# A change to a kernel

A Trainium2 kernel in raw Bass. Each change is traced through the code before it is run; then its result is given, and at the end why.

## The inputs

From the reference program:

~~~python
D_MODEL = 1024
BATCH = 1
SEQ = 512
DEPTH = 1
DEC_BATCH = 8
DEC_SEQ = 8
PAST_LEN = 4096
PAGE_SIZE = 128
N_META = 16
NORM_EPS = 1e-6
CONV_A_DIM = D_MODEL
CONV_A_W = 3
SSD_INNER = 2 * D_MODEL
SSD_HEADDIM = 64
SSD_HEADS = SSD_INNER // SSD_HEADDIM
SSD_STATE = 128
SSD_GROUPS = 4
SSD_HPG = SSD_HEADS // SSD_GROUPS
SSD_CONV_W = 4
SSD_CONV_DIM = SSD_INNER + 2 * SSD_GROUPS * SSD_STATE
SSD_CHUNK = 128
IN_DIM = 3 * CONV_A_DIM + SSD_INNER + SSD_CONV_DIM + SSD_HEADS + 2 * D_MODEL
PEER_HEADS = 8
N_KEYS = 128
N_EXPERTS = N_KEYS * N_KEYS
PEER_TOPK = 16
PEER_QDIM = 256
PEER_HALF = PEER_QDIM // 2
PEER_BLOCK = 256
kernel_name = 'hybrid_shortconv_ssd_peer_step'
_drawn_inputs = setup_inputs
def setup_inputs(seed: int = 0) -> dict:
    key = jax.random.key(seed)
    ks = jax.random.split(key, 32)
    f32 = jnp.float32
    nrm = lambda k, shape, scale: jax.random.normal(k, shape, f32) * scale
    dt_init = jnp.exp(jax.random.uniform(ks[10], (DEPTH, SSD_HEADS), f32, math.log(1e-3), math.log(1e-1)))
    return {
        'x_prompt': nrm(ks[0], (BATCH, SEQ, D_MODEL), 1.0),
        'x_sample': nrm(ks[1], (DEC_BATCH, DEC_SEQ, D_MODEL), 1.0),
        'state_conv_a': nrm(ks[2], (DEPTH, DEC_BATCH, CONV_A_W - 1, CONV_A_DIM), 1.0),
        'state_conv_ssd': nrm(ks[3], (DEPTH, DEC_BATCH, SSD_CONV_W - 1, SSD_CONV_DIM), 1.0),
        'state_ssm': nrm(ks[4], (DEPTH, DEC_BATCH, SSD_HEADS, SSD_HEADDIM, SSD_STATE), 0.1),
        'meta_tokens': nrm(ks[5], (N_META, D_MODEL), 1.0),
        'norm_mix_w': 1.0 + nrm(ks[6], (DEPTH, D_MODEL), 0.02),
        'w_in': nrm(ks[7], (DEPTH, D_MODEL, IN_DIM), D_MODEL ** -0.5),
        'conv_a_w': nrm(ks[8], (DEPTH, CONV_A_W, CONV_A_DIM), CONV_A_W ** -0.5),
        'w_a_out': nrm(ks[9], (DEPTH, CONV_A_DIM, D_MODEL), CONV_A_DIM ** -0.5),
        'ssd_conv_w': nrm(ks[11], (DEPTH, SSD_CONV_W, SSD_CONV_DIM), SSD_CONV_W ** -0.5),
        'ssd_conv_b': nrm(ks[12], (DEPTH, SSD_CONV_DIM), 0.01),
        'ssd_dt_bias': dt_init + jnp.log(-jnp.expm1(-dt_init)),
        'ssd_a_log': jnp.log(jax.random.uniform(ks[13], (DEPTH, SSD_HEADS), f32, 1.0, 16.0)),
        'ssd_d': 1.0 + nrm(ks[14], (DEPTH, SSD_HEADS), 0.1),
        'ssd_norm_w': 1.0 + nrm(ks[15], (DEPTH, SSD_INNER), 0.02),
        'w_ssd_out': nrm(ks[16], (DEPTH, SSD_INNER, D_MODEL), SSD_INNER ** -0.5),
        'w_o': nrm(ks[17], (DEPTH, D_MODEL, D_MODEL), D_MODEL ** -0.5),
        'norm_ffn_w': 1.0 + nrm(ks[18], (DEPTH, D_MODEL), 0.02),
        'peer_w_q': nrm(ks[19], (DEPTH, D_MODEL, PEER_HEADS * PEER_QDIM), D_MODEL ** -0.5),
        'peer_sub_keys': nrm(ks[20], (DEPTH, PEER_HEADS, 2, N_KEYS, PEER_HALF), PEER_HALF ** -0.5),
        'peer_u': nrm(ks[21], (DEPTH, N_EXPERTS, D_MODEL), D_MODEL ** -0.5),
        'peer_v': nrm(ks[22], (DEPTH, N_EXPERTS, D_MODEL), PEER_HEADS ** -0.5),
        'norm_final_w': 1.0 + nrm(ks[23], (D_MODEL,), 0.02),
    }
def setup_inputs(seed=0):
    import zlib
    import numpy as np
    out = dict(_drawn_inputs(seed))
    spreads = {}
    factors = {'ssd_conv_b': 3.666, 'ssd_norm_w': 8.775, 'norm_final_w': 24.361, 'norm_ffn_w': 12.853}
    for name, (base, spread) in spreads.items():
        noise = np.random.default_rng([zlib.crc32(name.encode()), seed]).standard_normal(out[name].shape)
        drawn = base * np.exp(spread * noise) if base else spread * noise
        out[name] = __import__('jax').numpy.asarray(drawn.astype(out[name].dtype))
    for name, factor in factors.items():
        out[name] = (out[name] * factor).astype(out[name].dtype)
    return out
~~~

## The kernel

This version passes the check below. Parts that the changes do not touch are left out, as marked.

~~~python
from contextlib import ExitStack
import concourse.bass as bass
from concourse import mybir
ALU = mybir.AluOpType
ACT = mybir.ActivationFunctionType
AX = mybir.AxisListType
F32 = mybir.dt.float32
F32R = mybir.dt.float32r
U32 = mybir.dt.uint32
P = 128
D = 1024
KT = D // P
N_META, SEQ = 16, 512
DEC_B, DEC_L = 8, 8
TP = N_META + SEQ
TS = DEC_B * DEC_L
T = TP + TS
HF = T // 2
HP = TP - HF
EPS = 1e-6
HEADS, HEADDIM, STATE = 32, 64, 128
GROUPS, HPG = 4, 8
GW = HPG * HEADDIM
XT = 2 * D // P
CT = XT + 2 * GROUPS
HA, HS = 2, 3
LA = HA + TP + DEC_B * (HA + DEC_L)
LS = HS + TP + DEC_B * (HS + DEC_L)
CHUNKS = [(0, N_META)] + [(N_META + P * c, P) for c in range(SEQ // P)] + [(TP, TS)]
NC = len(CHUNKS)
PH, NKEYS, TOPK = 8, 128, 16
TT = [(t, min(P, T - t)) for t in range(0, T, P)]
TB = 16
NB = T // TB
GI = 8
NG = NKEYS // GI
# ... lines 37 to 62 stand in the diff
    with ExitStack() as ctx:
        def at(name, off, shape, dt=F32):
            n = 4
            for s in shape[1:]:
                n *= s
            assert base + off + n <= end, (name, off + n, end - base)
            return nc.alloc_sbuf_tensor_at(name, shape, dt, offset=base + off)
        def sem(name):
            return ctx.enter_context(nc.semaphore(name))
        TW = 4 * T
        LSB, LAB = ((4 * w + 31) // 32 * 32 for w in (LS, LA))
# ... lines 74 to 81 left out
        ident = const("ident", [P, P])
# ... lines 83 to 87 left out
        ones = const("ones", [P, P])
# ... lines 89 to 93 left out
        news = const("news", [P, CT, 1 + DEC_B, HS])
        R_HT = pos[0]
        R_RING = R_HT + 2 * KT * TW
        R_XS = R_RING + (RAW + 4) * 4 * D
        R1 = R_XS + XT * TW
        R_TMP = R1 + 2 * KT * TW
        R_X = R_TMP + 18400
# ... lines 101 to 108 stand in the diff
        w_hi = at("w_hi", R_RING + RAW * 4 * D, [P, 2, D], F32R)
        w_lo = at("w_lo", R_RING + (RAW + 2) * 4 * D, [P, 2, D], F32R)
        x = at("x", R_X, [P, KT, T])
        xs = at("xs", R_XS, [P, XT, T])
        bc = at("bc", R1, [P, 2 * GROUPS, T])
        tmp = [at(f"tmp{i}", R_TMP + i * TW, [P, T]) for i in range(7)]
        sq, hf, var, inv, nw = tmp[0:2], tmp[2:4], tmp[4], tmp[5], tmp[6]
# ... lines 116 to 119 left out
        def scr(name, shape):
            n = 4
            for s in shape[1:]:
                n *= s
            r = at(name, spos[0], shape)
            spos[0] += (n + 31) // 32 * 32
            return r
        dq = scr("dq", [P, T])
        sp = [at(f"sp{i}", R_C + i * TW, [HEADS, T]) for i in range(4)]
        reset = scr("reset", [HEADS, T])
        dqT = scr("dqT", [P, NC, P])
        NE = NC - 1 + DEC_B
        bde = scr("bde", [HEADS, HEADS, NE])
        dend = scr("dend", [P, HEADS, NE])
        bd = scr("bd", [HEADS, HPG, P])
        wT = scr("wT", [P, HPG, P])
        xdt = scr("xdt", [P, GW])
        xde = scr("xde", [P, GW])
        ysb = scr("ysb", [P, GW])
        state = scr("state", [P, GROUPS, GW])
        bT = scr("bT", [P, P])
        cbm = scr("cbm", [P, P])
        bTm = scr("bTm", [TS, DEC_B, P])
# ... lines 143 to 160 stand in the diff
        def tk(name, shape, dt=F32):
            n = 4
            for s in shape[1:]:
# ... lines 164 to 166 left out
            assert tpos[0] <= R_X
# ... lines 168 to 192 left out
        ps = ctx.enter_context(nc.psum_tensor("ps", [P, 8, 512], F32))
        acc = [ps[:, 0:2, 0:HF], ps[:, 2:4, 0:HF]]
        ssp = ps[:, 4:6, 0:HF]
        S0, S1, S2, S3 = (ps[:, 4 + i, :] for i in range(4))
# ... lines 197 to 199 left out
        s_w = sem("weights_split")
        s_unit = sem("unit_used")
        s_accf = [sem("acc0_read"), sem("acc1_read")]
# ... lines 203 to 208 left out
        s_sq = sem("squares_ready")
        s_ss = sem("squares_summed")
        s_var = sem("variance_ready")
# ... lines 212 to 220 left out
        s_ds = sem("decays_ready")
        s_de = sem("decay_exp_done")
        s_dT = sem("decays_transposed")
        s_dTs = sem("decays_copied")
        s_bd = sem("head_rows_ready")
# ... lines 226 to 230 left out
        s_ysb = sem("chunk_output_ready")
        s_st = sem("chunk_states")
        s_state = sem("state_updated")
        s_yT = sem("output_turned")
        s_y2 = sem("output_merged")
        s_pl = sem("sample_state_loaded")
# ... lines 237 to 250 stand in the diff
        s_n = sem("group_normed_split")
        s_mf = sem("merge_ready")
        s_mhi = sem("merge_hi")
# ... lines 254 to 279 left out
        s_out = sem("states_stored")
        block = ctx.enter_context(nc.Block())
        def halves(a):
            return a.rearrange("p (a t) -> p a t", a=2)
        def pieces(a, line, h):
            tail = line[:, h + TP:].rearrange("p (b r) -> p b r", b=DEC_B)
            return [(a[:, 0, :], line[:, h:h + HF]), (a[:, 1, 0:HP], line[:, h + HF:h + TP]),
                    (a[:, 1, HP:HF].rearrange("p (b r) -> p b r", b=DEC_B), tail[:, :, h:])]
        def sample_view(a):
# ... lines 289 to 296 stand in the diff
        def _(sp_):
            sp_.dma_start(x[:], xT).then_inc(s_x, 16)
            sp_.dma_start(col[:], cols).then_inc(s_in, 16)
# ... lines 300 to 302 left out
            for n in range(RAW):
                sp_.dma_start(raw[:, n, :], units[n]).then_inc(ld[n], 16)
            def stream(n, r):
                sp_.wait_ge(s_w, n - RAW + 1)
                sp_.dma_start(raw[:, r, :], units[bass.ds(n, 1)].rearrange("a p k -> (a p) k")).then_inc(ld[r], 16)
# ... lines 308 to 310 left out
            for n in range(UNITS // RAW * RAW, UNITS):
                sp_.wait_ge(s_w, n - RAW + 1)
                sp_.dma_start(raw[:, n % RAW, :], units[n]).then_inc(ld[n % RAW], 16)
        @block.gpsimd
        def _(pool):
            chain = [0]
            def link(ins):
                chain[0] += 1
                ins.then_inc(s_pc, 1)
                pool.wait_ge(s_pc, chain[0])
# ... lines 321 to 340 left out
            def split_unit(r, s, landed, used, hi_done):
                pool.wait_ge(ld[r], landed)
                if used is not None:
                    pool.wait_ge(s_unit, used)
                pool.sem_inc(s_wbeg, 1)
                pool.tensor_scalar(w_hi[:, s, :], raw[:, r, :], 1.0, 1.0, ALU.mult, ALU.mult).then_inc(s_whi, 1)
                pool.wait_ge(s_whi, hi_done)
                pool.tensor_tensor(w_lo[:, s, :], raw[:, r, :], w_hi[:, s, :].bitcast(F32), ALU.subtract)\
                    .then_inc(s_w, 1)
# ... lines 350 to 353 left out
                    split_unit(r, r % 2, i * 16 + 16, i * RAW + r - 1, i * RAW + r + 1)
            for n in range(UNITS // RAW * RAW, UNITS):
                split_unit(n % RAW, n % 2, 16 * (n // RAW + 1), n - 1, n + 1)
# ... lines 357 to 372 stand in the diff
                for u in range(units_):
                    pe.wait_ge(s_w, n + u + 1)
                    unit(n + u, L, mov_hi, mov_lo, u * KT, u == 0, u == units_ - 1)
            def square_sums(r):
                for k in range(KT):
                    pe.wait_ge(s_sq, KT * r + k + 1)
                    for h in range(2):
                        last = mm(ssp[:, h, :], ones[:], sq[k % 2][:, h * HF:(h + 1) * HF],
                                  start=k == 0, stop=k == KT - 1)
                    last.then_inc(s_ss, 1)
# ... lines 383 to 398 stand in the diff
                for g in range(GROUPS):
                    s = c * GROUPS + g
                    ch = slice(t0, t0 + n)
                    Bg, Cg = bc[:, g, ch], bc[:, GROUPS + g, ch]
                    pe.wait_ge(s_bd, s + 1)
                    if s:
                        pe.wait_ge(s_y2, s)
                        pe.wait_ge(s_state, s)
                    else:
                        pe.wait_ge(s_dTs, NC + 1)
                    for hh in range(2):
                        mm((S1, S2)[hh][0:n, 0:4 * n].rearrange("p (h q) -> p h q", h=4), ones[0:HEADS, 0:n],
                           bd[:, 4 * hh:4 * hh + 4, 0:n], start=True, stop=True)
                    mm(S0[0:n, 0:n], Bg, Cg, start=True, stop=True)
                    pe.transpose(S0[0:n, P:2 * P], Bg, ident[:])
# ... lines 414 to 419 stand in the diff
                                  xdt[0:n, h * HEADDIM:(h + 1) * HEADDIM], start=True, stop=True)
                    if sample:
                        pe.wait_ge(s_pl, 16 * (g + 1))
                        cmf = cm[:].rearrange("p b r -> p (b r)")
                        for b in range(DEC_B):
                            last = mm(S2[0:n, :], cmf[:, b * TS:(b + 1) * TS], prev[:, b, :],
                                      start=b == 0, stop=b == DEC_B - 1)
                    elif c:
                        last = mm(S2[0:n, :], Cg, state[:, g, :], start=True, stop=True)
                    last.then_inc(s_y, 1)
                    if sample:
                        pe.wait_ge(s_ysb, s + 1)
                        for b in range(DEC_B):
                            k = g * DEC_B + b
                            if b >= 2:
                                pe.wait_ge(s_snew, k - 1)
                            mm((S3, S1)[b % 2], bTm[:, b, :], xde[0:n, :], start=True, stop=True)\
# ... lines 437 to 469 stand in the diff
            pe.wait_ge(s_m, KT)
            for j in range(KT):
                tile(U_WO + j, L_WO + j, m_hi, m_lo)
            for k in range(KT):
                pe.wait_ge(s_sq, KT + XT + k + 1)
                for h in range(2):
                    last = mm(ssp[:, h, :], ones[:], sq[k % 2][:, h * HF:(h + 1) * HF],
                              start=k == 0, stop=k == KT - 1)
                last.then_inc(s_ss, 1)
# ... lines 479 to 481 left out
            pe.wait_ge(s_q, N_WQ)
            pe.wait_ge(s_key, 16)
            L0 = U_PEER - L_SHIFT
            def unit_pair(m, half, mov):
                for b in range(2):
                    par = (L0 + b) % 2
                    pe.wait_ge(s_w, U_PEER + b + 1 + m)
                    pe.wait_ge(s_accf[par], (L0 + b) // 2 + half)
                    unit(None, None, mov[0], mov[1], slot=(U_PEER + b) % 2, par=par)
            def scores(tt):
                t0, n = TT[tt]
                for i in range(2 * PH):
                    last = mm(ps[0:n, 4 + i // 4, i % 4 * P:(i % 4 + 1) * P], q[:, i, t0:t0 + n],
                              key_sb[:, i, :], start=True, stop=True)
                last.then_inc(s_sc, 1)
            h_all = (g_hi, g_lo)
            scores(0)
            for tt, (t0, n) in enumerate(TT):
# ... lines 500 to 510 left out
                for i in range(3):
                    last = pe.transpose(S0[:, i * P:i * P + n], pick[0:n, i, :], ident[0:n, 0:n])
                last.then_inc(s_pkT, 1)
            def gates(b, par, first):
# ... lines 515 to 517 left out
                for j in range(TB):
                    last = mm(ps[:, 4 + j // 4, j % 4 * P:(j % 4 + 1) * P], oh_g[:, par, j, :],
                              oh_2[:, par, j, :], start=True, stop=True)
                last.then_inc(s_gm, 1)
# ... lines 522 to 541 left out
            for k in range(KT):
                pe.wait_ge(s_sq, 2 * KT + XT + k + 1)
                for h in range(2):
                    last = mm(ssp[:, h, :], ones[:], sq[k % 2][:, h * HF:(h + 1) * HF],
                              start=k == 0, stop=k == KT - 1)
                last.then_inc(s_ss, 1)
        @block.scalar
        def _(act):
            chain = [0]
            def link(ins):
                chain[0] += 1
                ins.then_inc(s_ac, 1)
                act.wait_ge(s_ac, chain[0])
            def squares(q0):
                for k in range(KT):
                    if k >= 2:
                        act.wait_ge(s_ss, q0 + k - 1)
                    act.activation(sq[k % 2][:], x[:, k, :], ACT.Square).then_inc(s_sq, 1)
            def hi_parts(r, out):
                for k in range(KT):
                    act.wait_ge(s_hf, r * KT + k + 1)
                    act.activation(out[:, k, :], hf[k % 2][:], ACT.Copy).then_inc(s_hhi, 1)
            act.wait_ge(s_x, 16)
            squares(0)
            act.wait_ge(s_var, 1)
# ... lines 567 to 569 left out
            act.wait_ge(s_unit, 1)
            act.activation(halves(sp[0][:]), acc[0][0:HEADS], ACT.Identity, bias=hd[:, 0:1])
            act.activation(halves(sp[1][:]), acc[0][0:HEADS], ACT.Abs, bias=hd[:, 0:1]).then_inc(s_accf[0], 1)
            act.wait_ge(s_accf[0], 1)
            act.activation(sp[2][:], sp[1][:], ACT.Exp, scale=-1.0).then_inc(s_spe, 1)
            act.activation(hd[:, 2:3], hd[:, 1:2], ACT.Exp).then_inc(s_spe, 1)
            act.wait_ge(s_sp, 1)
            act.activation(dq[64:96, :], dq[0:32, :], ACT.Exp).then_inc(s_de, 1)
            act.activation(sp[3][:], sp[2][:], ACT.Exp).then_inc(s_de, 1)
            for j in range(CT + 1):
                if j < CT:
# ... lines 581 to 587 left out
                    act.wait_ge(s_unit, n + 1)
                    ps_ = pieces(acc[n % 2], line, HS)
                    act.activation(ps_[0][1], ps_[0][0], ACT.Copy)
                    act.activation(ps_[1][1], ps_[1][0], ACT.Copy)
                    act.activation(ps_[2][1], ps_[2][0], ACT.Copy).then_inc(s_accf[n % 2], 1)
                if j:
                    i = j - 1
                    act.wait_ge(s_cv, i + 1)
                    cv = cv_s[i % 2]
                    dst = xs[:, i, :] if i < XT else bc[:, i - XT, :]
# ... lines 598 to 609 stand in the diff
                    s = c * GROUPS + g
                    if sample:
                        if g:
                            act.wait_ge(s_snew, DEC_B * g)
                            act.dma_start(ssm_s[:, g - 1], prev[:]).then_inc(s_po, 16)
                            act.wait_ge(s_po, 16 * g)
                        act.dma_start(prev[:], ssm_in[:, g]).then_inc(s_pl, 16)
# ... lines 617 to 671 stand in the diff
                    act.wait_ge(s_nf, j + 1)
                    act.activation(n_hi[:, j, :], hf[j % 2][:], ACT.Copy).then_inc(s_nhi, 1)
            for j in range(KT):
                act.wait_ge(s_mf, j + 1)
                act.activation(m_hi[:, j, :], ma[:, j, :], ACT.Copy).then_inc(s_mhi, 1)
# ... lines 677 to 679 left out
            act.wait_ge(s_var, 2 + GROUPS)
# ... lines 681 to 684 left out
            for j in range(N_WQ):
                n, L = U_WQ + j, U_WQ - L_SHIFT + j
                act.wait_ge(s_unit, n + 1)
                link(act.activation(halves(q[:, j, :]), acc[L % 2], ACT.Copy))
                act.sem_inc(s_accf[L % 2], 1)
                act.sem_inc(s_q, 1)
            L0 = U_PEER - L_SHIFT
            def gelu(m, half, b, first=False):
                par = (L0 + b) % 2
                if not first:
                    act.wait_ge(s_as[b], half * 16)
                act.wait_ge(s_unit, U_PEER + 1 + m)
                act.activation(halves(ge[b][:]), acc[par], ACT.Gelu).then_inc(s_accf[par], 1)
                act.wait_ge(s_accf[par], (L0 + b) // 2 + 1 + half)
# ... lines 699 to 720 left out
            def gates_out(b, par, stored):
                act.wait_ge(s_gm, b + 1)
                if stored is not None:
                    act.wait_ge(s_gs[par], stored)
                act.activation(gt[:, par].rearrange("p i t -> p t i"),
                               ps[:, 4:8, :].rearrange("p a (t i) -> p (a t) i", i=P),
                               ACT.Copy).then_inc(s_gt, 1)
                act.wait_ge(s_gt, b + 1)
                act.dma_start(gate_dram[:, :, bass.ds(b, 1)].rearrange("g p a i t -> p g (a i t)"),
                              gt[:, par].rearrange("p (g i) t -> p g (i t)", g=NG))\
                    .then_inc(s_gs[par], 16)
# ... lines 732 to 752 left out
            def hi_part(g, u, par):
                act.wait_ge(s_pm, g * GI + u + 1)
                act.activation(p_hi[par][:, u, :], abuf[:, u // 4, u % 4, :], ACT.Copy).then_inc(s_phi, 1)
# ... lines 756 to 780 left out
            act.wait_ge(s_var, 3 + GROUPS)
# ... lines 782 to 785 left out
            act.wait_ge(s_out, 48)
# ... lines 787 to 789 left out
        def _(dve):
            chain = [0]
            def link(ins):
                chain[0] += 1
# ... lines 794 to 802 stand in the diff
                link(tt_(nw[:], nw[:], var[:], ALU.mult))
                link(ts_(nw[:], nw[:], -0.5, 1.5, ALU.mult, ALU.add))
                link(tt_(inv[:], inv[:], nw[:], ALU.mult))
            def normed(r, w, out_lo, out_hi):
                for k in range(KT + 1):
                    if k < KT:
                        if k >= 2:
                            dve.wait_ge(s_h, r * KT + k - 1)
                        stt(hf[k % 2][:], x[:, k, :], c_(w, k), inv[:], ALU.mult, ALU.mult).then_inc(s_hf, 1)
# ... lines 812 to 855 left out
            dve.sem_inc(s_ds, 1)
            dve.sem_inc(s_sp, 1)
            for j in range(CT):
                line, cv = line_s[j % 2], cv_s[j % 2]
                W = LS - HS
                dve.wait_ge(s_accf[(U_XBC + j) % 2], (U_XBC + j) // 2 + 1)
# ... lines 862 to 864 left out
                link(stt(cv[:, 0:W], line[:, 1:W + 1], c_("cs", 4 * j + 1), cv[:, 0:W], ALU.mult, ALU.add))
                link(stt(cv[:, 0:W], line[:, 2:W + 2], c_("cs", 4 * j + 2), cv[:, 0:W], ALU.mult, ALU.add))
# ... lines 867 to 872 stand in the diff
                sample = c == NC - 1
                mask = smask[:].rearrange("p b r -> p (b r)") if sample else causal[0:n, 0:n]
                for g in range(GROUPS):
                    s = c * GROUPS + g
                    hs = slice(g * HPG, (g + 1) * HPG)
# ... lines 878 to 886 stand in the diff
                    cq = ps[0:n, 5:7, 0:4 * n].rearrange("p a (h q) -> p a h q", h=4)
                    ck = dqT[0:n, c, g * HPG:(g + 1) * HPG].rearrange("p (a h) -> p a h", a=2)\
                        .unsqueeze(3).to_broadcast([n, 2, 4, n])
                    tt_(seg[0:n, :, 0:n].rearrange("p (a h) q -> p a h q", a=2), cq, ck, ALU.subtract)\
                        .then_inc(s_seg, 1)
                    tt_(cbm[0:n, 0:n], S0[0:n, 0:n], mask, ALU.mult)
                    xg = S3[0:n, :].rearrange("p (h w) -> p h w", h=HPG)
                    tt_(xdt[0:n, :].rearrange("p (h w) -> p h w", h=HPG), xg, per_head(1, HEADDIM), ALU.mult)
                    if sample:
                        tt_(bTm[:], S0[0:n, P:2 * P].unsqueeze(1).to_broadcast([n, DEC_B, P]),
                            rowmask[:].unsqueeze(2).to_broadcast([n, DEC_B, P]), ALU.mult)
                    else:
                        dve.tensor_copy(bT[0:n, :], S0[0:n, P:2 * P])
                    link(tt_(xde[0:n, :].rearrange("p (h w) -> p h w", h=HPG), xg, per_head(3, HEADDIM), ALU.mult))
# ... lines 901 to 906 stand in the diff
                                 S2[0:n, :].rearrange("p (h w) -> p h w", h=HPG), per_head(2, HEADDIM), ALU.mult))
                        tt_(ysb[0:n, :], ysb[0:n, :], S1[0:n, :], ALU.add).then_inc(s_ysb, 1)
                    else:
                        dve.tensor_copy(ysb[0:n, :], S1[0:n, :]).then_inc(s_ysb, 1)
                    def decay(e):
                        return dend[:, hs, e:e + 1].to_broadcast([P, HPG, HEADDIM])
                    if sample:
# ... lines 914 to 920 left out
                        dve.sem_inc(s_state, 1)
# ... lines 922 to 932 left out
                    for j in range(4):
                        xj = xs[:, 4 * g + j, t0:t0 + n]
                        last = stt(xj, xj, c_("dd", 4 * g + j), S0[:, j * n:(j + 1) * n], ALU.mult, ALU.add)
                    last.then_inc(s_y2, 1)
# ... lines 937 to 989 stand in the diff
                tt_(ma[:, j, :], ma[:, j, :], mt[j % 2][:], ALU.add).then_inc(s_mf, 1)
                dve.wait_ge(s_mhi, j + 1)
                tt_(m_lo[:, j, :], ma[:, j, :], m_hi[:, j, :].bitcast(F32), ALU.subtract).then_inc(s_m, 1)
            dve.wait_ge(s_xr, 16)
            for j in range(KT):
                L = L_WO + j
                dve.wait_ge(s_unit, U_WO + j + 1)
                link(tt_(halves(x[:, j, :]), halves(x[:, j, :]), acc[L % 2], ALU.add))
                dve.sem_inc(s_accf[L % 2], 1)
                dve.sem_inc(s_x1, 1)
            rsqrt(1.0 / D, 2 * KT + XT, 2 + GROUPS)
            normed(1, "ffn", g_lo, g_hi)
            def top16(vals, idx, src, src2, rows):
                for i in range(rows):
                    last = dve.max(vals[:, i, 0:8], src[:, i, :])
                link(last)
                for i in range(rows):
                    dve.max_index(idx[:, i, 0:8], vals[:, i, 0:8], src[:, i, :])
                    last = dve.match_replace(src2[:, i, :], vals[:, i, 0:8], src[:, i, :], LOWEST)
                link(last)
                for i in range(rows):
                    last = dve.max(vals[:, i, 8:16], src2[:, i, :])
                link(last)
                for i in range(rows):
                    last = dve.max_index(idx[:, i, 8:16], vals[:, i, 8:16], src2[:, i, :])
                link(last)
            for tt, (t0, n) in enumerate(TT):
                dve.wait_ge(s_scs, tt + 1)
                top16(top[0:n], topi[0:n], sc[0:n], sc2[0:n], 2 * PH)
                dve.sem_inc(s_scf, 1)
# ... lines 1020 to 1040 left out
                for i, eq in enumerate((cand, cand2)):
                    e4 = eq[0:n].rearrange("p h (k j) -> p h k j", j=TOPK)
                    tt_(e4, e4, keyf[:, :, i, :].unsqueeze(2).to_broadcast(shape), ALU.mult).then_inc(s_dc, 1)
# ... lines 1044 to 1053 left out
                tt_(pick[0:n, 2, :].rearrange("p (h k) -> p h k", h=PH), best[0:n],
                    sm[0:n, 1, :].unsqueeze(2).to_broadcast([n, PH, TOPK]), ALU.mult).then_inc(s_pk, 1)
            def one_hots(b, par, first, t):
# ... lines 1057 to 1060 left out
                for j in range(TB):
                    last = ts_(oh_g[:, par, j, :], iota[:], pickT[:, 0, t(j, 1)], pickT[:, 2, t(j, 1)],
                               ALU.is_equal, ALU.mult)
                last.then_inc(s_oh, 1)
# ... lines 1065 to 1073 left out
            def group(g, par, add):
                for u in range(GI):
# ... lines 1076 to 1084 left out
                    tt_(p_lo[par][:, u, :], a, p_hi[par][:, u, :].bitcast(F32), ALU.subtract).then_inc(s_p, 1)
            def add_tile(g, u):
                p_ = (L0 + u) % 2
                dve.wait_ge(s_unit, g * KT + (U_PEER + NKEYS + u + 1))
                tt_(halves(x[:, u, :]), halves(x[:, u, :]), acc[p_], ALU.add).then_inc(s_x2, 1)
                dve.wait_ge(s_x2, g * KT + u + 1)
                dve.sem_inc(s_accf[p_], 1)
# ... lines 1092 to 1103 left out
def inputs_of(x_prompt, x_sample, state_conv_a, state_conv_ssd, state_ssm, meta_tokens, norm_mix_w, w_in,
# ... lines 1105 to 1107 left out
    A = lambda a: np.asarray(a)
    tokens = np.concatenate([A(meta_tokens), A(x_prompt)[0], A(x_sample).reshape(TS, D)], 0)
    xT = np.ascontiguousarray(tokens.reshape(T, KT, P).transpose(2, 1, 0))
    def tiles(w):
        return w.reshape(KT, P, -1, P).transpose(2, 1, 0, 3).reshape(-1, P, D)
    wi = A(w_in)[0]
    o = np.cumsum([0, D, D, D, 2 * D, CT * P, HEADS, D, D])
    aB, aC, aX, z, xbc, dt, ga, gb = (wi[:, o[i]:o[i + 1]] for i in range(8))
    dt_p = np.zeros((D, P), wi.dtype)
    dt_p[:, :HEADS] = dt
    units = np.empty((UNITS, P, D), wi.dtype)
# ... lines 1119 to 1129 stand in the diff
    units[U_WQ:U_PEER] = tiles(A(peer_w_q)[0])
    uu = A(peer_u)[0].reshape(NKEYS, NKEYS, KT, P).transpose(1, 3, 2, 0).reshape(NG, GI, P, D)
    vv = A(peer_v)[0].reshape(NKEYS, NG, GI, KT, P).transpose(1, 3, 0, 2, 4).reshape(NG, KT, P, D)
    e = units[U_PEER:].reshape(2 * NG, GI, P, D)
    e[:NG], e[NG:] = uu, vv
    keys = np.ascontiguousarray(A(peer_sub_keys)[0].transpose(3, 0, 1, 2).reshape(P, 2 * PH, NKEYS))
# ... lines 1136 to 1170 left out
~~~

## The check

Each version is built for the chip and then run in the instruction-level simulator with its race detector on. The run must end, and the outputs must be finite and agree with the reference within bounds. A version can fail by a data race, a semaphore race, a deadlock, NaN or inf, wrong values, a read of memory that it has not written, or a refusal by the build. The simulator fills memory that was never written with NaN and refuses most reads of bytes that still belong to an earlier tile.

## Change 1, to the kernel above

~~~diff
--- before.py
+++ after.py
@@ -37,26 +37,30 @@
 LOWEST = -3.0e38
 M_TOP = 8 * len(TT)
 M_GATE = M_TOP + 2 * NB
-N_DT, N_XBC, N_A, N_AO, N_GB, N_Z, N_SO, N_WO, N_WQ = 1, CT, 3 * KT, 2 * KT, KT, XT, 2 * KT, KT, 2 * KT
+N_DT, N_XBC, N_A, N_Z, N_GB, N_GA, N_AO, N_SO, N_WO, N_WQ = 1, CT, 3 * KT, XT, KT, KT, KT, 2 * KT, KT, 2 * KT
 U_DT = 0
 U_XBC = U_DT + N_DT
 U_A = U_XBC + N_XBC
-U_AO = U_A + N_A
-U_GB = U_AO + N_AO
-U_Z = U_GB + N_GB
-U_SO = U_Z + N_Z
+U_Z = U_A + N_A
+U_GB = U_Z + N_Z
+U_GA = U_GB + N_GB
+U_AO = U_GA + N_GA
+U_SO = U_AO + N_AO
 U_WO = U_SO + N_SO
 U_WQ = U_WO + N_WO
 U_PEER = U_WQ + N_WQ
 UNITS = U_PEER + 2 * NKEYS
+SPILL = U_GA - U_A
 L_WO = U_SO + KT
 L_SHIFT = U_WO - L_WO
+TURN0 = 4
 RAW = 4
 COLS = dict(mix=0, ffn=8, fin=16, ca=24, cs=48, cb=144, sn=168, dd=184)
 NCOLS = 200
 def trunk(nc, xT, units, keys, cols, heads, hist_a, hist_s, ssm_in,
           yT, new_a, new_s, ssm_p, ssm_s):
     gate_dram = nc.dram_tensor("gate_scratch", [NG, P, NB, GI, TB], F32).ap()
+    spill = nc.dram_tensor("parked_tiles", [SPILL, P, T], F32).ap()
     act_dram = nc.dram_tensor("activation_scratch", [NKEYS, P, T], F32).ap()
     base = ((nc.sbuf_base + 63) // 64) * 64
     end = nc.sbuf_usable_end
@@ -101,8 +105,8 @@
         R_MA = R_X + KT * TW
         h_hi = at("h_hi", R_HT, [P, KT, T], F32R)
         h_lo = at("h_lo", R_HT + KT * TW, [P, KT, T], F32R)
-        m_hi = at("m_hi", R_HT, [P, KT, T], F32R)
-        m_lo = at("m_lo", R_HT + KT * TW, [P, KT, T], F32R)
+        m_hi = at("m_hi", R1, [P, KT, T], F32R)
+        m_lo = at("m_lo", R1 + KT * TW, [P, KT, T], F32R)
         g_hi = at("g_hi", R_HT, [P, KT, T], F32R)
         g_lo = at("g_lo", R_HT + KT * TW, [P, KT, T], F32R)
         raw = at("raw", R_RING, [P, RAW, D])
@@ -143,18 +147,18 @@
         cm = scr("cm", [P, DEC_B, TS + DEC_L])
         seg = at("seg", R_C, [P, HPG, P])
         prev = scr("prev", [P, DEC_B, GW])
+        stage = [scr(f"stage{i}", [P, T]) for i in range(2)]
         v_hi = at("v_hi", R1, [P, KT, T], F32R)
         v_lo = at("v_lo", R1 + KT * TW, [P, KT, T], F32R)
         line_a = at("line_a", R_TMP, [P, LA])
         cv_a = at("cv_a", R_TMP + LAB, [P, LA])
-        c_sb = at("c_sb", R_TMP + 2 * LAB, [P, T])
-        v_f = at("v_f", R_TMP + 2 * LAB + TW, [P, T])
-        bra = [at(f"bra{i}", R_TMP + i * TW, [P, T]) for i in range(2)]
-        sga = [at(f"sga{i}", R_TMP + (2 + i) * TW, [P, T]) for i in range(2)]
+        v_f = at("v_f", R_TMP + 2 * LAB, [P, T])
+        cxb = [at("cxb0", R_X + 4 * TW, [P, 3, T]), at("cxb1", R_TMP + 4 * TW, [P, 3, T])]
         ma = at("ma", R_MA, [P, KT, T])
         sgb = at("sgb", R_X, [P, KT, T])
         n_hi = at("n_hi", R_XS, [P, XT, T], F32R)
-        n_lo = at("n_lo", R1, [P, XT, T], F32R)
+        zb = [at(f"zb{i}", R_X + 4 * i * TW, [P, 4, T]) for i in range(2)]
+        n_lo = at("n_lo", R_HT, [P, XT, T], F32R)
         mt = [at(f"mt{i}", R_TMP + i * TW, [P, T]) for i in range(2)]
         q = at("q", R_XS, [P, 2 * PH, T])
         tpos = [R1]
@@ -237,14 +241,13 @@
         s_sst = sem("sample_state_product")
         s_snew = sem("sample_state_updated")
         s_po = sem("sample_state_stored")
-        s_cc = sem("c_ready")
+        s_parked = [sem("parked0"), sem("parked1")]
+        s_cxb = [sem("cxb_loaded0"), sem("cxb_loaded1")]
+        s_zl = [sem("silu_z_loaded0"), sem("silu_z_loaded1")]
+        s_gbl = [sem("gate_b_loaded0"), sem("gate_b_loaded1")]
         s_vf = sem("v_ready")
         s_vhi = sem("v_hi_ready")
         s_v = sem("v_split")
-        s_bra = sem("branch_a_gated_inputs")
-        s_ma = sem("branch_a_merged")
-        s_gb = sem("gate_b_ready")
-        s_z = sem("silu_z_ready")
         s_gz = sem("gated_ready")
         s_nf = sem("group_normed_ready")
         s_nhi = sem("group_normed_hi")
@@ -289,8 +292,6 @@
             return a.rearrange("p (b r) -> p b r", b=DEC_B)
         def line_out(cv, h):
             return sample_view(cv[:, h + TP:])[:, :, 0:DEC_L]
-        def sz(j):
-            return hf[j % 2]
         def c_(name, i):
             return col[:, COLS[name] + i:COLS[name] + i + 1]
         @block.sync
@@ -357,16 +358,23 @@
         @block.tensor
         def _(pe):
             mm = pe.matmul
-            def unit(n, L, mov_hi, mov_lo, k0=0, start=True, stop=True, slot=None, par=None):
+            def unit(n, L, mov_hi, mov_lo, k0=0, start=True, stop=True, slot=None, par=None,
+                     ks=(0, KT)):
                 s = n % 2 if slot is None else slot
                 a = acc[L % 2 if par is None else par]
-                for k in range(KT):
+                for k in range(*ks):
                     wh, wl = (w[:, s, k * P:(k + 1) * P] for w in (w_hi, w_lo))
                     for i, (w, m) in enumerate(((wh, mov_hi), (wh, mov_lo), (wl, mov_hi))):
                         for h in range(2):
                             last = mm(a[:, h, :], w, m[:, k0 + k, h * HF:(h + 1) * HF],
                                       start=start and k == 0 and i == 0, stop=stop and k == KT - 1 and i == 2)
-                last.then_inc(s_unit, 1)
+                if ks[1] == KT:
+                    last.then_inc(s_unit, 1)
+            def part(n, k0, k1):
+                if k0 == 0:
+                    pe.wait_ge(s_accf[n % 2], n // 2)
+                    pe.wait_ge(s_w, n + 1)
+                unit(n, n, h_hi, h_lo, ks=(k0, k1))
             def tile(n, L, mov_hi, mov_lo, units_=1):
                 if L >= 2:
                     pe.wait_ge(s_accf[L % 2], L // 2)
@@ -383,16 +391,19 @@
             pe.wait_ge(s_c, 1)
             square_sums(0)
             pe.wait_ge(s_h, KT)
-            for n in range(U_DT, U_A):
+            for n in range(U_DT, U_A + 1):
                 tile(n, n, h_hi, h_lo)
-            pe.wait_ge(s_ds, 1)
-            for c, (t0, n) in enumerate(CHUNKS):
-                if c:
+                c = n - U_XBC - TURN0
+                if c == 0:
+                    pe.wait_ge(s_ds, 1)
+                elif 0 < c <= NC:
                     pe.wait_ge(s_dTs, c)
-                pe.transpose(S0[0:n, 0:P], dq[:, t0:t0 + n], ident[:]).then_inc(s_dT, 1)
-            pe.wait_ge(s_dTs, NC)
-            mm(S0[:, 0:HEADS * NE], ones[0:HEADS, :], bde[:].rearrange("p h e -> p (h e)"),
-               start=True, stop=True).then_inc(s_dT, 1)
+                if 0 <= c < NC:
+                    t0, w = CHUNKS[c]
+                    pe.transpose(S0[0:w, 0:P], dq[:, t0:t0 + w], ident[:]).then_inc(s_dT, 1)
+                elif c == NC:
+                    mm(S0[:, 0:HEADS * NE], ones[0:HEADS, :], bde[:].rearrange("p h e -> p (h e)"),
+                       start=True, stop=True).then_inc(s_dT, 1)
             pe.wait_ge(s_xbc, CT)
             for c, (t0, n) in enumerate(CHUNKS):
                 sample = c == NC - 1
@@ -414,6 +425,8 @@
                     for j in range(4):
                         last = pe.transpose(S3[0:n, j * P:(j + 1) * P], xs[:, 4 * g + j, ch], ident[:])
                     last.then_inc(s_pre, 1)
+                    beside = U_A + 1 + 2 * s
+                    part(beside, 0, KT)
                     pe.wait_ge(s_wT, s + 1)
                     for h in range(HPG):
                         last = mm(S1[0:n, h * HEADDIM:(h + 1) * HEADDIM], wT[0:n, h, 0:n],
@@ -437,33 +450,30 @@
                                 .then_inc(s_sst, 1)
                     else:
                         mm(S3, bT[0:n, :], xde[0:n, :], start=True, stop=True).then_inc(s_st, 1)
-                        pe.wait_ge(s_ysb, s + 1)
+                    if beside + 1 < U_GA:
+                        part(beside + 1, 0, KT // 2)
+                    pe.wait_ge(s_ysb, s + 1)
                     for j in range(4):
                         last = pe.transpose(S0[:, j * n:(j + 1) * n], ysb[0:n, j * P:(j + 1) * P],
                                             ident[0:n, 0:n])
                     last.then_inc(s_yT, 1)
-            for n in range(U_A, U_AO):
+                    if beside + 1 < U_GA:
+                        part(beside + 1, KT // 2, KT)
+            for n in range(U_GA, U_AO):
                 tile(n, n, h_hi, h_lo)
-            for i in range(KT):
-                n = U_AO + 2 * i
-                if i == 0:
-                    pe.wait_ge(s_v, KT)
+            pe.wait_ge(s_v, KT)
+            for g in range(GROUPS):
+                n = U_AO + 2 * g
                 tile(n, n, v_hi, v_lo)
-                tile(n + 1, n + 1, h_hi, h_lo)
-            for n in range(U_GB, U_Z):
-                tile(n, n, h_hi, h_lo)
-            for j in range(XT + 1):
-                if j < XT:
-                    tile(U_Z + j, U_Z + j, h_hi, h_lo)
-                if j:
-                    i = j - 1
-                    pe.wait_ge(s_sq, KT + i + 1)
-                    if i % 4 == 0 and i:
-                        pe.wait_ge(s_var, 1 + i // 4)
+                for j in range(4 * g, 4 * g + 4):
+                    pe.wait_ge(s_sq, KT + j + 1)
+                    if j % 4 == 0 and g:
+                        pe.wait_ge(s_var, 1 + g)
                     for h in range(2):
-                        last = mm(ssp[:, h, :], ones[:], sq[i % 2][:, h * HF:(h + 1) * HF],
-                                  start=i % 4 == 0, stop=i % 4 == 3)
+                        last = mm(ssp[:, h, :], ones[:], sq[j % 2][:, h * HF:(h + 1) * HF],
+                                  start=j % 4 == 0, stop=j % 4 == 3)
                     last.then_inc(s_ss, 1)
+                tile(n + 1, n + 1, v_hi, v_lo)
             pe.wait_ge(s_n, XT)
             for j in range(KT):
                 tile(U_SO + 2 * j, U_SO + j, n_hi, n_lo, 2)
@@ -598,12 +608,25 @@
                     act.activation(dst[:, 0:TP], cv[:, 0:TP], ACT.Silu, bias=c_("cb", i))
                     act.activation(sample_view(dst[:, TP:]), line_out(cv, HS), ACT.Silu, bias=c_("cb", i))\
                         .then_inc(s_xbc, 1)
-            for c, (t0, n) in enumerate(CHUNKS):
-                act.wait_ge(s_dT, c + 1)
-                act.activation(dqT[0:n, c, :], S0[0:n, 0:P], ACT.Copy).then_inc(s_dTs, 1)
-            act.wait_ge(s_dT, NC + 1)
-            act.activation(dend[:].rearrange("p h e -> p (h e)"), S0[:, 0:HEADS * NE], ACT.Copy)\
-                .then_inc(s_dTs, 1)
+                c = j - TURN0
+                if 0 <= c < NC:
+                    w = CHUNKS[c][1]
+                    act.wait_ge(s_dT, c + 1)
+                    act.activation(dqT[0:w, c, :], S0[0:w, 0:P], ACT.Copy).then_inc(s_dTs, 1)
+                elif c == NC:
+                    act.wait_ge(s_dT, NC + 1)
+                    act.activation(dend[:].rearrange("p h e -> p (h e)"), S0[:, 0:HEADS * NE], ACT.Copy)\
+                        .then_inc(s_dTs, 1)
+            def park(n):
+                b = n - U_A
+                if b >= 2:
+                    act.wait_ge(s_parked[b % 2], 16 * (b // 2))
+                act.wait_ge(s_unit, n + 1)
+                f = ACT.Copy if n < U_Z else ACT.Silu if n < U_GB else ACT.Sigmoid
+                act.activation(halves(stage[b % 2][:]), acc[n % 2], f).then_inc(s_accf[n % 2], 1)
+                act.wait_ge(s_accf[n % 2], n // 2 + 1)
+                act.dma_start(spill[b], stage[b % 2][:]).then_inc(s_parked[b % 2], 16)
+            park(U_A)
             for c, (t0, n) in enumerate(CHUNKS):
                 sample = c == NC - 1
                 for g in range(GROUPS):
@@ -617,55 +640,53 @@
                     act.wait_ge(s_seg, s + 1)
                     link(act.activation(seg[0:n, :, 0:n], seg[0:n, :, 0:n], ACT.Relu, scale=-1.0))
                     act.activation(seg[0:n, :, 0:n], seg[0:n, :, 0:n], ACT.Exp, scale=-1.0).then_inc(s_exp, 1)
+                    for n in range(U_A + 1 + 2 * s, min(U_A + 3 + 2 * s, U_GA)):
+                        park(n)
                 if c == NC - 2:
                     act.wait_ge(s_state, (NC - 1) * GROUPS)
                     act.dma_start(ssm_p, state[:]).then_inc(s_out, 16)
             act.wait_ge(s_snew, DEC_B * GROUPS)
             act.dma_start(ssm_s[:, GROUPS - 1], prev[:]).then_inc(s_po, 16)
             act.dma_start(new_s, news[:]).then_inc(s_out, 16)
+            for b in range(2):
+                act.wait_ge(s_parked[b], 16 * SPILL // 2)
+            act.wait_ge(s_y2, NC * GROUPS)
+            act.wait_ge(s_po, 16 * GROUPS)
+            act.wait_ge(s_out, 32)
+            def load_cxb(i):
+                act.dma_start(cxb[i % 2][:], spill[3 * i:3 * i + 3].rearrange("a p t -> p a t"))\
+                    .then_inc(s_cxb[i % 2], 16)
+            def load_z(g):
+                z0 = U_Z - U_A + 4 * g
+                act.dma_start(zb[g % 2][:], spill[z0:z0 + 4].rearrange("a p t -> p a t")).then_inc(s_zl[g % 2], 16)
+            load_cxb(0)
+            load_cxb(1)
+            load_z(0)
             for i in range(KT):
-                n = U_A + 3 * i
-                act.wait_ge(s_unit, n + 1)
-                if i == 0:
-                    act.wait_ge(s_y2, NC * GROUPS)
-                    act.wait_ge(s_po, 16 * GROUPS)
-                    act.wait_ge(s_out, 32)
-                else:
-                    act.wait_ge(s_v, i)
-                act.activation(halves(c_sb[:]), acc[n % 2], ACT.Copy).then_inc(s_accf[n % 2], 1)
                 act.wait_ge(s_vf, i + 1)
                 act.activation(v_hi[:, i, :], v_f[:], ACT.Copy).then_inc(s_vhi, 1)
+                if i + 2 < KT:
+                    load_cxb(i + 2)
+                elif i == KT - 2:
+                    load_z(1)
+                n = U_GA + i
+                act.wait_ge(s_unit, n + 1)
+                act.activation(halves(ma[:, i, :]), acc[n % 2], ACT.Sigmoid).then_inc(s_accf[n % 2], 1)
             act.wait_ge(s_v, KT)
             act.dma_start(new_a, newa[:]).then_inc(s_out, 16)
-            for i in range(KT):
-                n = U_AO + 2 * i
-                if i >= 2:
-                    act.wait_ge(s_ma, i - 1)
-                act.wait_ge(s_unit, n + 1)
-                act.activation(halves(bra[i % 2][:]), acc[n % 2], ACT.Copy).then_inc(s_accf[n % 2], 1)
-                act.wait_ge(s_unit, n + 2)
-                act.activation(halves(sga[i % 2][:]), acc[(n + 1) % 2], ACT.Sigmoid)\
-                    .then_inc(s_accf[(n + 1) % 2], 1)
-            for i in range(KT):
-                n = U_GB + i
-                act.wait_ge(s_unit, n + 1)
-                act.activation(halves(sgb[:, i, :]), acc[n % 2], ACT.Sigmoid).then_inc(s_accf[n % 2], 1)
-            act.wait_ge(s_ma, KT)
-            def z_silu(j):
-                n = U_Z + j
-                if j % 4 == 0 and j:
-                    act.wait_ge(s_n, j)
-                act.wait_ge(s_unit, n + 1)
-                act.activation(halves(sz(j)[:]), acc[n % 2], ACT.Silu).then_inc(s_accf[n % 2], 1)
-            def z_square(j):
-                act.wait_ge(s_gz, j + 1)
-                if j >= 2:
-                    act.wait_ge(s_ss, KT + j - 1)
-                act.activation(sq[j % 2][:], xs[:, j, :], ACT.Square).then_inc(s_sq, 1)
             for g in range(GROUPS):
                 for j in range(4 * g, 4 * g + 4):
-                    z_silu(j)
-                    z_square(j)
+                    act.wait_ge(s_gz, j + 1)
+                    if j >= 2:
+                        act.wait_ge(s_ss, KT + j - 1)
+                    act.activation(sq[j % 2][:], xs[:, j, :], ACT.Square).then_inc(s_sq, 1)
+                if g + 2 < GROUPS:
+                    load_z(g + 2)
+                else:
+                    i0 = 4 * (g - 2)
+                    b0 = U_GB - U_A + i0
+                    act.dma_start(sgb[:, i0:i0 + 4, :], spill[b0:b0 + 4].rearrange("a p t -> p a t"))\
+                        .then_inc(s_gbl[g - 2], 16)
                 act.wait_ge(s_var, 2 + g)
                 act.activation(inv[:], var[:], ACT.Sqrt).then_inc(s_std, 1)
                 for j in range(4 * g, 4 * g + 4):
@@ -794,9 +815,11 @@
                 ins.then_inc(s_dc, 1)
                 dve.wait_ge(s_dc, chain[0])
             tt_, ts_, stt = dve.tensor_tensor, dve.tensor_scalar, dve.scalar_tensor_tensor
-            def rsqrt(scale, ss_done, std_done):
+            def rsqrt(scale, ss_done, std_done, between=None):
                 dve.wait_ge(s_ss, ss_done)
                 ts_(halves(var[:]), ssp, scale, EPS, ALU.mult, ALU.add).then_inc(s_var, 1)
+                if between:
+                    between()
                 dve.wait_ge(s_std, std_done)
                 link(dve.reciprocal(inv[:], inv[:]))
                 link(tt_(nw[:], inv[:], inv[:], ALU.mult))
@@ -867,6 +890,13 @@
                 dve.tensor_copy(news[:, j, 0, :], line[:, TP:HS + TP])
                 dve.tensor_copy(news[:, j, 1:, :], sample_view(line[:, HS + TP:])[:, :, DEC_L:])
                 stt(cv[:, 0:W], line[:, 3:W + 3], c_("cs", 4 * j + 3), cv[:, 0:W], ALU.mult, ALU.add).then_inc(s_cv, 1)
+            def head_rows(s):
+                t0, n = CHUNKS[s // GROUPS]
+                h0 = s % GROUPS * HPG
+                tt_(bd[:, :, 0:n], ident[0:HEADS, h0:h0 + HPG].unsqueeze(2).to_broadcast([HEADS, HPG, n]),
+                    dq[0:HEADS, t0:t0 + n].unsqueeze(1).to_broadcast([HEADS, HPG, n]), ALU.mult)\
+                    .then_inc(s_bd, 1)
+            head_rows(0)
             dve.wait_ge(s_dTs, NC + 1)
             dve.wait_ge(s_xbc, CT)
             for c, (t0, n) in enumerate(CHUNKS):
@@ -878,9 +908,6 @@
                     def per_head(i, w):
                         return dqT[0:n, c, i * 32 + g * HPG:i * 32 + (g + 1) * HPG].unsqueeze(2)\
                             .to_broadcast([n, HPG, w])
-                    tt_(bd[:, :, 0:n], ident[0:HEADS, hs].unsqueeze(2).to_broadcast([HEADS, HPG, n]),
-                        dq[0:HEADS, t0:t0 + n].unsqueeze(1).to_broadcast([HEADS, HPG, n]), ALU.mult)\
-                        .then_inc(s_bd, 1)
                     if sample:
                         dve.tensor_copy(cm[:, :, 0:DEC_L], sample_view(bc[:, GROUPS + g, TP:T]))
                     dve.wait_ge(s_pre, s + 1)
@@ -901,6 +928,8 @@
                     dve.wait_ge(s_exp, s + 1)
                     tt_(wT[0:n, :, 0:n], seg[0:n, :, 0:n],
                         cbm[0:n, 0:n].unsqueeze(1).to_broadcast([n, HPG, n]), ALU.mult).then_inc(s_wT, 1)
+                    if s + 1 < NC * GROUPS:
+                        head_rows(s + 1)
                     dve.wait_ge(s_y, s + 1)
                     if c:
                         link(tt_(ysb[0:n, :].rearrange("p (h w) -> p h w", h=HPG),
@@ -937,53 +966,47 @@
             dve.wait_ge(s_y2, NC * GROUPS)
             dve.memset(line_a[:, 0:HA], 0.0)
             for i in range(KT):
-                n = U_A + 3 * i
                 W = LA - HA
                 dve.tensor_copy(sample_view(line_a[:, HA + TP:])[:, :, 0:HA], hista[:, i])
-                dve.wait_ge(s_accf[n % 2], n // 2 + 1)
-                dve.wait_ge(s_unit, n + 2)
-                px = pieces(acc[(n + 1) % 2], line_a, HA)
-                cpc = [c_sb[:, 0:HF], c_sb[:, HF:TP], sample_view(c_sb[:, TP:T])]
-                tt_(px[0][1], px[0][0], cpc[0], ALU.mult)
-                tt_(px[1][1], px[1][0], cpc[1], ALU.mult)
-                tt_(px[2][1], px[2][0], cpc[2], ALU.mult).then_inc(s_accf[(n + 1) % 2], 1)
-                dve.wait_ge(s_accf[(n + 1) % 2], (n + 1) // 2 + 1)
+                C, X, B = (cxb[i % 2][:, a, :] for a in range(3))
+                dve.wait_ge(s_cxb[i % 2], 16 * (i // 2 + 1))
+                tt_(line_a[:, HA:HA + TP], C[:, 0:TP], X[:, 0:TP], ALU.mult)
+                link(tt_(sample_view(line_a[:, HA + TP:])[:, :, HA:], sample_view(C[:, TP:]),
+                         sample_view(X[:, TP:]), ALU.mult))
                 link(ts_(cv_a[:, 0:W], line_a[:, 0:W], c_("ca", 3 * i), None, ALU.mult))
                 link(stt(cv_a[:, 0:W], line_a[:, 1:W + 1], c_("ca", 3 * i + 1), cv_a[:, 0:W], ALU.mult, ALU.add))
                 link(stt(cv_a[:, 0:W], line_a[:, 2:W + 2], c_("ca", 3 * i + 2), cv_a[:, 0:W], ALU.mult, ALU.add))
                 dve.tensor_copy(newa[:, i, 0, :], line_a[:, TP:HA + TP])
                 dve.tensor_copy(newa[:, i, 1:, :], sample_view(line_a[:, HA + TP:])[:, :, DEC_L:])
-                dve.wait_ge(s_unit, n + 3)
-                a = acc[(n + 2) % 2]
-                vs = [v_f[:, 0:HF], v_f[:, HF:TP], sample_view(v_f[:, TP:T])]
-                co = [cv_a[:, 0:HF], cv_a[:, HF:TP], line_out(cv_a, HA)]
-                ao = [a[:, 0, :], a[:, 1, 0:HP], sample_view(a[:, 1, HP:HF])]
-                tt_(vs[0], ao[0], co[0], ALU.mult)
-                tt_(vs[1], ao[1], co[1], ALU.mult)
-                link(tt_(vs[2], ao[2], co[2], ALU.mult))
-                dve.sem_inc(s_accf[(n + 2) % 2], 1)
-                dve.sem_inc(s_vf, 1)
+                tt_(v_f[:, 0:TP], B[:, 0:TP], cv_a[:, 0:TP], ALU.mult)
+                tt_(sample_view(v_f[:, TP:]), sample_view(B[:, TP:]), line_out(cv_a, HA), ALU.mult)\
+                    .then_inc(s_vf, 1)
                 dve.wait_ge(s_vhi, i + 1)
                 tt_(v_lo[:, i, :], v_f[:], v_hi[:, i, :].bitcast(F32), ALU.subtract).then_inc(s_v, 1)
-            for i in range(KT):
-                n = U_AO + 2 * i
-                dve.wait_ge(s_accf[(n + 1) % 2], (n + 1) // 2 + 1)
-                dve.wait_ge(s_accf[n % 2], n // 2 + 1)
-                tt_(ma[:, i, :], bra[i % 2][:], sga[i % 2][:], ALU.mult).then_inc(s_ma, 1)
+            def gate_group(g):
+                dve.wait_ge(s_zl[g % 2], 16 * (g // 2 + 1))
+                for j in range(4):
+                    tt_(xs[:, 4 * g + j, :], xs[:, 4 * g + j, :], zb[g % 2][:, j, :], ALU.mult).then_inc(s_gz, 1)
+            def branch_a_out(i):
+                dve.wait_ge(s_unit, U_AO + i + 1)
+                tt_(halves(ma[:, i, :]), halves(ma[:, i, :]), acc[(U_AO + i) % 2], ALU.mult)\
+                    .then_inc(s_accf[(U_AO + i) % 2], 1)
+            gate_group(0)
             for g in range(GROUPS):
-                for j in range(4 * g, 4 * g + 4):
-                    n = U_Z + j
-                    dve.wait_ge(s_accf[n % 2], n // 2 + 1)
-                    tt_(xs[:, j, :], xs[:, j, :], sz(j)[:], ALU.mult).then_inc(s_gz, 1)
-                rsqrt(1.0 / GW, KT + 4 * g + 4, 2 + g)
+                branch_a_out(2 * g)
+                rsqrt(1.0 / GW, KT + 4 * g + 4, 2 + g, (lambda: gate_group(g + 1)) if g + 1 < GROUPS else None)
                 for j in range(4 * g, 4 * g + 4):
                     if j > 4 * g + 1:
                         dve.wait_ge(s_n, j - 1)
                     stt(hf[j % 2][:], xs[:, j, :], c_("sn", j), inv[:], ALU.mult, ALU.mult).then_inc(s_nf, 1)
                     dve.wait_ge(s_nhi, j + 1)
                     tt_(n_lo[:, j, :], hf[j % 2][:], n_hi[:, j, :].bitcast(F32), ALU.subtract).then_inc(s_n, 1)
+                    if j == 4 * g + 1:
+                        branch_a_out(2 * g + 1)
             for j in range(KT):
                 L = U_SO + j
+                if j % 4 == 0:
+                    dve.wait_ge(s_gbl[j // 4], 16)
                 dve.wait_ge(s_unit, U_SO + 2 * j + 2)
                 link(tt_(halves(mt[j % 2][:]), acc[L % 2], halves(sgb[:, j, :]), ALU.mult))
                 dve.sem_inc(s_accf[L % 2], 1)
@@ -1119,11 +1142,11 @@
     units[U_DT:U_XBC] = tiles(dt_p)
     units[U_XBC:U_A] = tiles(xbc)
     for i, w in enumerate((aC, aX, aB)):
-        units[U_A + i:U_AO:3] = tiles(w)
-    units[U_AO:U_GB:2] = tiles(A(w_a_out)[0])
-    units[U_AO + 1:U_GB:2] = tiles(ga)
-    units[U_GB:U_Z] = tiles(gb)
-    units[U_Z:U_SO] = tiles(z)
+        units[U_A + i:U_Z:3] = tiles(w)
+    units[U_AO:U_SO] = tiles(A(w_a_out)[0])
+    units[U_GA:U_AO] = tiles(ga)
+    units[U_GB:U_GA] = tiles(gb)
+    units[U_Z:U_GB] = tiles(z)
     so = A(w_ssd_out)[0].reshape(2, KT, P, KT, P).transpose(3, 0, 2, 1, 4).reshape(2 * KT, P, D)
     units[U_SO:U_WO] = so
     units[U_WO:U_WQ] = tiles(A(w_o)[0])
~~~

### Trace

1. Hunks in order.
- Unit table reordered (A, Z, GB, GA, AO, SO); `SPILL`, `TURN0`, DRAM `spill`.
- `m_hi/m_lo` move from R_HT to R1.
- `stage`, `cxb`, `zb` are new; `v_f` moves; `n_lo` moves from R1 to R_HT; `c_sb`, `bra`, `sga`, `sz` go.
- Semaphores `s_parked`, `s_cxb`, `s_zl`, `s_gbl` replace `s_cc`, `s_bra`, `s_ma`, `s_gb`, `s_z`.
- PE: `ks`/`part`; decay transposes inside the conv loop; projection tiles beside the scan (acc banks 0-3 beside S0-S3 in 4-7); AO beside the square sums.
- ACT: decay copies in the conv loop, `park`, reloads, sigmoid into `ma`.
- DVE: `between`, `head_rows`, branch A from `cxb`, `gate_group`, `branch_a_out`.
- Host: unit placement.

2. Constants. CT=24, so U_XBC=1, U_A=25, U_Z=49, U_GB=65, U_GA=73, U_AO=81, U_SO=89, U_WO=105, U_WQ=113, U_PEER=129. The old order also gave U_SO=25+24+16+8+16=89, so later parities keep their values. SPILL=48. Host slices: `units[U_A + i:U_Z:3]` gives 8 units each in order C, X, B; z fills 49-64, gb 65-72, ga 73-80, AO 81-88. These match the three functions in `park`.

3. Decay transposes in the conv loop. PE at n=5 has c=0: `pe.wait_ge(s_ds, 1)`, then S0, `s_dT`=1. ACT at j=4 first waits for unit 5 (`s_unit` 6), then `s_dT` 1, and copies. Could this be circular? `s_ds` is raised by DVE before its conv loop, and ACT's `s_de` work precedes its j loop. PE at n=6 needs `s_accf[0]`>=3, from ACT j=3, then `s_dTs`>=1 from j=4. At n=11 (c=6) `s_dTs`>=6 comes from j=9, and `s_dT` 7 releases ACT j=10. At n=25, c=20 does nothing; `s_accf[1]`>=12 is met by units 1,3,...,23. No cycle. Do early writes of `dqT` and `dend` hit the conv lines? `dq` and `bde`, already live before conv, lie around `dqT` in the consecutive `scr` area, and `dend` follows `bde`; the origin and the line buffers' addresses are left out.

4. Tiles beside the scan. s runs 0 to 23; `beside` = 26+2s, so s=0 covers 26, 27; s=12 covers 50, 51; s=23 covers 72 alone, since 73 is not below U_GA. `part` waits `s_accf[n % 2]` >= n//2. At n=26 that is 13, reached by units 0 to 24. At n=50 it is 25, reached by `park(48)` in s=11. The half tile: `start and k == 0` is true only in the first half, and `last.then_inc(s_unit, 1)` only when `ks[1] == KT`. Between halves PE transposes into S0, bank 4. The Trainium skill's PSUM page says `first_mm` clears bits only in its own bank and written quadrants, so banks 0-3 keep their sums.

5. Deadlock question: ACT's `park(27+2s)` waits for the second half, which PE issues after `s_ysb` s+1 and the y transposes. DVE reaches ysb after `s_exp` and `s_y`, and ACT raised `s_exp` before parking. PE then goes to s+1 and needs only `s_bd`, `s_y2`, `s_state` before its transposes. For samples, ACT waits `s_snew` 8g after parking the previous group, and PE has issued the earlier sample products by then. `prev` is loaded before the `s_seg` wait. It closes.

6. Weight slots. Unit n's split waits `s_unit`>=n-1, so a half-done unit keeps its slot until its second half raises `s_unit`.

7. `head_rows(s+1)` overwrites `bd` while PE may still read it? DVE has passed `dve.wait_ge(s_pre, s + 1)`, an increment on a transpose after the `bd` matmuls, and matmuls complete in program order. PE waits `s_bd` s+1 before reading. s=23 is skipped by `if s + 1 < NC * GROUPS`. `head_rows(0)` now precedes the `s_xbc` wait; it reads `dq`, which is complete before `s_ds`.

8. Stage reuse. b=2 waits `s_parked[0]`>=16, b=47 waits `s_parked[1]`>=368. Each activation is awaited through `s_accf[n % 2]` before its DMA, so issue order is not relied on. One DMA per semaphore is in flight. The final wait is 16*48//2=384 on each, before any reload, so the DRAM read follows the landed writes.

9. Reload overlays. TW=2432. `cxb0` covers R_X+4..7 TW, `zb0` 0..4, `zb1` 4..8, `cxb1` R_TMP+9728..17024, within 18400. `line_a`, `cv_a`, `v_f` end at 2464+2464+2432=7360. Do the loads hit live scan buffers? They follow `s_y2` 24, `s_po` 64, `s_out` 32 and the parked waits. `load_cxb(i + 2)` follows `s_vf` i+1, raised after DVE's last read. `load_z(1)` covers `cxb0`, but is issued at i=6, after `s_vf` 7; i=7 uses `cxb1`. `var`, `inv`, `nw` overlap `cxb1` and are written only after DVE has ended branch A.

10. Branch A. Both products precede `link`; DVE is FIFO and the wait is on the later one. `v_f` is rewritten only after `dve.wait_ge(s_vhi, i + 1)`. All operands are SBUF with matching [128, 8, 8] sample views. `ma[i]` is written by ACT from unit 73+i. `branch_a_out(0)` waits `s_unit` 82, and tile 81 had waited `s_accf[1]`>=40, which is the sigmoid of unit 79; ACT order covers `ma[0]`. `ma[7]` (unit 80) precedes tile 82 through `s_accf[0]`>=41.

11. Gate phase, g=0: DVE gates 4 rows, takes AO tile 81, waits `s_ss` 12, writes `var`, gates group 1, then waits `s_std`. PE g=1 starts with tile 83, needing `s_accf[1]`>=41 from `branch_a_out(0)`, and restarts ssp after `s_var`>=2. At g=3, tile 88 needs `s_accf[0]`>=44: units 0,2,...,86, the last from `branch_a_out(5)`. Then `branch_a_out(7)` follows. `load_z(2)` overwrites `zb0` after `s_gz` 4; `load_z(3)` overwrites `zb1` after `s_gz` 8; sgb halves follow `s_gz` 12 and 16. Sample values for `s_zl` are 16, 32. The lambda runs within the same g.

12. `n_lo` in R_HT replaces h. Its first write follows `branch_a_out(0)`, so unit 81 is complete and GA's last read of h with it. `m` in R1 replaces v: its first write follows `s_unit` U_SO+2, after AO's last read. `g` in R_HT is written after the output projections have consumed `n_lo`.

13. Does a peer buffer from `tpos = [R1]` fill while WO still reads `m`? `top16` and later work follow scores, which follow WO in PE order. The `key_sb` load line is left out, with its address, so it cannot be settled. The `scr` growth is 2*2432=4864 bytes, and where its area ends cannot be formed, since its origin is left out.

14. Weighing: every printed wait closes. The riskiest new access is `load_z(1)` over `cxb0`, closed by `act.wait_ge(s_vf, i + 1)` at i=6. What remains is the unseen placement of the key load and of the scratch area. The forecast is a pass.

Verdict before the run: it passes the check (chance of passing: 78 in 100).

### Result

The version read memory that it had not written, or went out of bounds.

~~~text
RuntimeError: Attempt to read data for sbuf tensor seg_104 (id: 61) accessed memory that's potentially conflicting with
  - line_s0_81 (line 73, 
~~~

## Trying a fix

The message says that a read through `seg` touched bytes conflicting with `line_s0`; it is cut after "(line 73, ". In the scalar engine's scan, `n` is the chunk width from `for c, (t0, n) in enumerate(CHUNKS)`. The added `for n in range(U_A + 1 + 2 * s, min(U_A + 3 + 2 * s, U_GA)):` rebinds it. After s=0 it parks 26 and 27, so at s=1, still in the 16-wide first chunk, the Relu reads `seg[0:27, :, 0:27]`. The vector engine wrote only `seg[0:16, :, 0:16]`; the excess still likely belongs to a convolution line. In 128-wide chunks the same rebinding leaves part of `seg` unprocessed. A repair has to keep the width through all four groups. Renaming the parking loop's variable does so at the source. The other added loops and helpers printed do not rebind a width still in use.

~~~diff
--- before.py
+++ after.py
@@ -641,6 +641,6 @@
                     link(act.activation(seg[0:n, :, 0:n], seg[0:n, :, 0:n], ACT.Relu, scale=-1.0))
                     act.activation(seg[0:n, :, 0:n], seg[0:n, :, 0:n], ACT.Exp, scale=-1.0).then_inc(s_exp, 1)
-                    for n in range(U_A + 1 + 2 * s, min(U_A + 3 + 2 * s, U_GA)):
-                        park(n)
+                    for beside in range(U_A + 1 + 2 * s, min(U_A + 3 + 2 * s, U_GA)):
+                        park(beside)
                 if c == NC - 2:
                     act.wait_ge(s_state, (NC - 1) * GROUPS)
~~~

With the width kept, every Relu and Exp reads exactly the `seg` block that the vector engine wrote, in all six chunks. The patch adds no buffer, wait or increment, and 26 to 72 are still parked in order, so counts and space stay as they were. The remaining risk is a second fault behind the first: the reload overlays, the reordered gate phase, or `m_hi` and `m_lo` at R1 beside the unseen key buffer. The printed waits close, so a pass is more likely. Chance of passing: 77 in 100.

The patched version passed the check.

The run confirms that keeping the chunk width removes the refused read and that no second fault stood behind it in the check; the patched version was not run on a chip. The patch cures the fault. It gives up nothing of the change: 26 to 72 are still parked in the same order beside the scan, and no wait is added. The printed code shows no other place to mend.

## Why change 1 failed

The deciding rules are Python's name scope, from the code, and the checker's refusal of bytes of an earlier tile: an inner `for` target is a name of the whole function and keeps its last value until it is bound again, here to the width only at the next chunk. Before the change the printed scan bound no other `n`; its `n = U_A + 3 * i` came after the scan.

A chip would be harmed too (not run): at s=5 `n` is 35 instead of 128, so Relu and Exp cover 35 by 35 of each 128 by 128 block.

The trace in hindsight. Steps 4, 5 and 8 walked the parking loop for counts and slots but never quoted its header beside the two `seg[0:n, :, 0:n]` lines above it. Step 5 said "ACT raised `s_exp` before parking", which leaves open what width the next group would process. The closing claim of step 14, "every printed wait closes", concerned waits, whereas the fault lies in a slice bound. The patched version bears this out: it changes no wait and passes.

Step 9's "TW=2432" is also false: T is 528+64=592, so TW is 2368. `cxb1` then spans R_TMP+9472 to 16576, `line_a`, `cv_a` and `v_f` end at 7296, and the two `stage` buffers in step 13 add 4736 bytes. The overlay conclusions survive these corrections.

To carry over. When a change adds a Python loop inside an unrolled loop, check whether its variable rebinds a name that the code around it still reads before that name is bound again, as a slice bound or otherwise. Then trace the next trip of the enclosing loop with the value left behind.
